# A change to a kernel

A Trainium2 kernel in Tile. Each change is traced through the code before it is run; then its result is given, and at the end why.

## The inputs

From the reference program:

~~~python
D_MODEL = 1024
BATCH = 1
SEQ = 1024
DEPTH = 1
DEC_BATCH = 1
DEC_SEQ = 64
PAST_LEN = 1024
CHUNK = 64
Q_BLOCK = 128
HEAD_DIM = 64
N_HEADS_A = 8
N_KV_A = 2
N_IDX_HEADS = 8
IDX_DIM = 64
TOPK_MAX = 256
N_HEADS_B = 8
MIX_WIDTH = (N_HEADS_A + N_HEADS_B) * HEAD_DIM
ROT_DIM = HEAD_DIM // 4
ROPE_THETA = 500000.0
D_FF = 2816
LN_EPS = 1e-5
ALPHA = (2.0 * DEPTH) ** 0.25
BETA = (8.0 * DEPTH) ** -0.25
COL_SIZES = (N_HEADS_A * HEAD_DIM, N_KV_A * HEAD_DIM, N_KV_A * HEAD_DIM,
             N_IDX_HEADS * IDX_DIM, IDX_DIM, N_IDX_HEADS,
             N_HEADS_B * HEAD_DIM, N_HEADS_B * HEAD_DIM, N_HEADS_B * HEAD_DIM, N_HEADS_B)
N_IN = sum(COL_SIZES)
kernel_name = "hybrid_dsa_fox_streaming_step"
_drawn_inputs = setup_inputs
def setup_inputs(seed: int = 0) -> dict:
    key = jax.random.key(seed)
    ks = jax.random.split(key, 24)
    f32 = jnp.float32
    nrm = lambda k, shape, scale: jax.random.normal(k, shape, f32) * scale
    cache_rows = (DEPTH, DEC_BATCH, PAST_LEN)
    return {
        "x_prompt": nrm(ks[0], (BATCH, SEQ, D_MODEL), 1.0),
        "x_sample": nrm(ks[1], (DEC_BATCH, DEC_SEQ, D_MODEL), 1.0),
        "cache_k_a": nrm(ks[2], cache_rows + (N_KV_A, HEAD_DIM), 1.0),
        "cache_v_a": nrm(ks[3], cache_rows + (N_KV_A, HEAD_DIM), 1.0),
        "cache_kidx_a": nrm(ks[4], cache_rows + (IDX_DIM,), 1.0),
        "cache_k_b": nrm(ks[5], cache_rows + (N_HEADS_B, HEAD_DIM), 1.0),
        "cache_v_b": nrm(ks[6], cache_rows + (N_HEADS_B, HEAD_DIM), 1.0),
        "cache_logf_b": jax.nn.log_sigmoid(jax.random.uniform(ks[7], cache_rows + (N_HEADS_B,), f32, 1.0, 5.0)
                                           + nrm(ks[8], cache_rows + (N_HEADS_B,), 1.0)),
        "w_in": nrm(ks[9], (DEPTH, D_MODEL, N_IN), D_MODEL ** -0.5),
        "b_f": jax.random.uniform(ks[10], (DEPTH, N_HEADS_B), f32, 1.0, 5.0),
        "w_out": nrm(ks[11], (DEPTH, MIX_WIDTH, D_MODEL), BETA * MIX_WIDTH ** -0.5),
        "ln1_g": 1.0 + nrm(ks[12], (DEPTH, D_MODEL), 0.05),
        "ln1_b": nrm(ks[13], (DEPTH, D_MODEL), 0.02),
        "ffn1_w_gate": nrm(ks[14], (DEPTH, D_MODEL, D_FF), D_MODEL ** -0.5),
        "ffn1_w_up": nrm(ks[15], (DEPTH, D_MODEL, D_FF), D_MODEL ** -0.5),
        "ffn1_w_down": nrm(ks[16], (DEPTH, D_FF, D_MODEL), BETA * D_FF ** -0.5),
        "ln2_g": 1.0 + nrm(ks[17], (DEPTH, D_MODEL), 0.05),
        "ln2_b": nrm(ks[18], (DEPTH, D_MODEL), 0.02),
        "ln3_g": 1.0 + nrm(ks[19], (DEPTH, D_MODEL), 0.05),
        "ln3_b": nrm(ks[20], (DEPTH, D_MODEL), 0.02),
        "ffn2_w_gate": nrm(ks[21], (DEPTH, D_MODEL, D_FF), D_MODEL ** -0.5),
        "ffn2_w_up": nrm(ks[22], (DEPTH, D_MODEL, D_FF), D_MODEL ** -0.5),
        "ffn2_w_down": nrm(ks[23], (DEPTH, D_FF, D_MODEL), BETA * D_FF ** -0.5),
    }
def setup_inputs(seed=0):
    import zlib
    import numpy as np
    out = dict(_drawn_inputs(seed))
    spreads = {}
    factors = {'cache_logf_b': 4.972, 'ln2_b': 2.862, 'ln3_b': 2.951}
    for name, (base, spread) in spreads.items():
        noise = np.random.default_rng([zlib.crc32(name.encode()), seed]).standard_normal(out[name].shape)
        drawn = base * np.exp(spread * noise) if base else spread * noise
        out[name] = __import__('jax').numpy.asarray(drawn.astype(out[name].dtype))
    for name, factor in factors.items():
        out[name] = (out[name] * factor).astype(out[name].dtype)
    return out
~~~

## The kernel

This version passes the check below. Parts that the changes do not touch are left out, as marked.

~~~python
from contextlib import ExitStack
import numpy as np
import concourse.bass as bass
import concourse.tile as tile
from concourse import mybir
from concourse._compat import with_exitstack
F32 = mybir.dt.float32
F32R = mybir.dt.float32r
F16 = mybir.dt.float16
I32 = mybir.dt.int32
AF = mybir.ActivationFunctionType
ALU = mybir.AluOpType
P = 128
D = 1024
KD = D // P
SEQ = 1024
DEC = 64
PAST = 1024
FF = 2816
NF = FF // P
NT = 9
GN = (384, 384, 320)
HD = 64
TOPK = 256
ALPHA = 2.0 ** 0.25
LN_EPS = 1e-5
NEG = -1.0e30
LOW = -3.0e38
BIG = 3.0e38
IDXW = 8.0 ** -0.5
C_QA, C_KA, C_VA, C_QI, C_KI, C_WI, C_QB, C_KB, C_VB, C_FB = (
    0, 512, 640, 768, 1280, 1344, 1352, 1864, 2376, 2888)
def rows_of(t):
    return P if t < 8 else DEC
@with_exitstack
def hybrid_step(ctx: ExitStack, tc: tile.TileContext, i, o):
    nc = tc.nc
    V, S, G, PE, DMA = nc.vector, nc.scalar, nc.gpsimd, nc.tensor, nc.sync
# ... lines 39 to 48 left out
    def w2(name):
        return i[name].rearrange("l a b -> (l a) b")
    cst = ctx.enter_context(tc.tile_pool(name="cst", bufs=1))
    xpool = ctx.enter_context(tc.tile_pool(name="xp", bufs=1))
    wp = ctx.enter_context(tc.tile_pool(name="wp", bufs=3))
    mp = ctx.enter_context(tc.tile_pool(name="mp", bufs=2))
    sp = ctx.enter_context(tc.tile_pool(name="sp", bufs=6))
    ps = ctx.enter_context(tc.tile_pool(name="ps", bufs=2, space=bass.MemoryType.PSUM))
    dp = ctx.enter_context(tc.tile_pool(name="dp", bufs=1, space=bass.MemoryType.DRAM))
    def big(name):
        return ps.tile([P, 1024], F32, tag="big", name=name, bufs=2)
    def sm(name):
        return ps.tile([P, 512], F32, tag="sm", name=name, bufs=4)
    ident = cst.tile([P, P], F32, name="ident")
    DMA.dma_start(ident, i["c_ident"])
    xh = [xpool.tile([P, KD, 384], F32R, name=f"xh{g}") for g in range(3)]
    xl = [xpool.tile([P, KD, 384 if g < 2 else 320], F32R, name=f"xl{g}") for g in range(3)]
    def f(ap):
        return ap.bitcast(F32)
    def split(hi, lo, src):
        S.copy(hi, src)
        V.tensor_tensor(lo, src, f(hi), ALU.subtract)
    def mm(out, lhsT, rhs, start, stop):
        PE.matmul(out, lhsT, rhs, start=start, stop=stop)
    def lhs(t, k):
        g, c = t // 3, (t % 3) * P
        hi = xh[g][:, k, c:c + P]
        return hi, (xl[g][:, k, c:c + P] if t < 8 else None)
    def to_xT(t, z):
        g, c, r = t // 3, (t % 3) * P, rows_of(t)
        for hf in range(2):
# ... lines 80 to 89 left out
    def wsplit(src, shape=None):
        st = wp.tile([P, 1024], F32, tag="st", name="wst")
        DMA.dma_start(st if shape is None else st.rearrange("p (a b) -> p a b", a=shape), src)
        wh = wp.tile([P, 1024], F32R, tag="wh", name="wh")
        wl = wp.tile([P, 1024], F32R, tag="wl", name="wl")
        split(wh, wl, st)
        return wh, wl
    def ffn_a(wg, wu, hT):
        for ff in range(NF):
# ... lines 99 to 115 left out
            for g in range(3):
                sg = mp.tile([P, 384], F32, tag="hsh", name="sg")
# ... lines 118 to 142 left out
    def h_split(hT):
        def get(g, k):
            n = GN[g]
            hh = mp.tile([P, 384], F32R, tag="hsh", name="hh")
            hl = mp.tile([P, 384], F32R, tag="hsl", name="hl")
            split(hh[:, :n], hl[:, :n], hT[g][:, k, :])
            if g == 2:
                G.tensor_copy(hh[:, 320:384], f(hl[:, 256:320]))
            return [(hh[:, j * P:(j + 1) * P], hl[:, j * P:(j + 1) * P] if 3 * g + j < 8 else None)
                    for j in range(3)]
        return get
    def layer_norm(t, z, acc, gt, bt):
        r = rows_of(t)
        for hf in range(2):
# ... lines 157 to 160 left out
        st = sp.tile([P, 2, 6], F32, tag="bst", name="bst")
        mv = sp.tile([P, 2], F32, tag="bmv", name="bmv")
        rs = sp.tile([P, 1], F32, tag="brs", name="brs")
        for hf in range(2):
            V.bn_stats(st[:r, hf, :], z[:r, hf * 512:(hf + 1) * 512])
        V.bn_aggr(mv[:r], st[:r])
        ve = sp.tile([P, 2], F32, tag="bve", name="bve")
# ... lines 168 to 176 left out
    def x_src(t):
        return x_p[t * P:(t + 1) * P, :] if t < 8 else x_s
    def load_gb(gt, bt, gn, bn):
        DMA.dma_start(gt, i[gn].to_broadcast([P, D]))
        DMA.dma_start(bt, i[bn].to_broadcast([P, D]))
    h1d = [dp.tile([P, D], F32, name=f"h1d{t}") for t in range(NT)]
    h2d = [dp.tile([P, D], F32, name=f"h2d{t}") for t in range(NT)]
    def ffn(wg, wu, wd, gn, bn, res, emit):
        with tc.tile_pool(name="hp", bufs=1) as hp:
            hT = [hp.tile([P, NF, GN[g]], F32, tag=f"hT{g}", name=f"hT{g}") for g in range(3)]
            ffn_a(wg, wu, hT)
            st = {}
            def pre(g):
                if g == 0:
                    zz = hp.tile([P, 8, D], F32, tag="hT0", name="zz")
                    st["zz"] = zz
                for j in range(3):
                    t = 3 * g + j
                    r = rows_of(t)
                    DMA.dma_start(st["zz"][:r, t % 6, :], res(t)[:r])
                if g == 0:
                    load_gb(st["zz"][:, 6, :], st["zz"][:, 7, :], gn, bn)
            def post(t, acc):
                z = st["zz"][:, t % 6, :]
                layer_norm(t, z, acc, st["zz"][:, 6, :], st["zz"][:, 7, :])
                emit(t, z)
            gemm_b(NF, h_split(hT), wd, pre, post)
    for t in range(NT):
        r = rows_of(t)
        xt = wp.tile([P, 1024], F32, tag="st", name="xt")
        DMA.dma_start(xt[:r], x_src(t))
        to_xT(t, xt)
    def emit1(t, z):
        r = rows_of(t)
        to_xT(t, z)
        DMA.dma_start(h1d[t][:r], z[:r])
    ffn(w2("ffn1_w_gate"), w2("ffn1_w_up"), w2("ffn1_w_down"), "ln1_g", "ln1_b", x_src, emit1)
    TT = SEQ + DEC
    qiT = [dp.tile([4, 2, P, P], F32, name=f"qiT{t}") for t in range(NT)]
    qaT = dp.tile([4, 2, P, TT], F32, name="qaT")
    qbT = dp.tile([4, 2, P, TT], F32, name="qbT")
    kaT = dp.tile([1, 2, P, TT], F32, name="kaT")
    kbT = dp.tile([4, 2, P, TT], F32, name="kbT")
    kacT = dp.tile([1, 2, P, PAST], F32, name="kacT")
    kbcT = dp.tile([4, 2, P, PAST], F32, name="kbcT")
    vaS = dp.tile([TT, 2, 2, HD], F32, name="vaS")
    vbS = dp.tile([TT, 8, 2, HD], F32, name="vbS")
    vacS = dp.tile([PAST, 2, 2, HD], F32, name="vacS")
    vbcS = dp.tile([PAST, 8, 2, HD], F32, name="vbcS")
    cumd_p = dp.tile([8, SEQ], F32, name="cumd_p")
    cumd_s = dp.tile([8, TT], F32, name="cumd_s")
    def oview(name, extra):
        return o[name].rearrange("l b s h d -> (l b s) (h d)" if extra else "l b s h -> (l b s) h")
    def out_rows(name_p, name_s, extra, t):
        if t < 8:
            return oview(name_p, extra)[t * P:(t + 1) * P, :]
        return oview(name_s, extra)
    OFF = {}
# ... lines 235 to 240 left out
    NSC = off
    ap_ = tc.tile_pool(name="att", bufs=1)
    att = ap_.__enter__()
    sc = att.tile([P, NSC], F32, name="sc")
    junk = att.tile([P, TT], F16, name="junk")
    csum = att.tile([P, TT], F16, name="csum")
    rope = att.tile([P, NT, 2, 8], F32, name="rope")
    DMA.dma_start(rope, i["c_rope"])
    caus = att.tile([P, P], F32, name="caus")
    DMA.dma_start(caus, i["c_causal"])
    causs = att.tile([P, DEC], F32, name="causs")
    DMA.dma_start(causs, i["c_causal_s"])
    chm = att.tile([P, 256], F32, name="chm")
    DMA.dma_start(chm, i["c_chunk"])
    fl = att.tile([P, NT, 32], F32, name="fl")
    G.memset(fl, 0.0)
    cq = att.tile([P, 8, 32], F32, name="cq")
    cqs = att.tile([P, 4], F32, name="cqs")
    bfb = att.tile([P, 8], F32, name="bfb")
    DMA.dma_start(bfb, i["b_f"].to_broadcast([P, 8]))
    pin_ = tc.tile_pool(name="pin", bufs=1)
    pin = pin_.__enter__()
    def rope_apply(t, ot, c0, nh):
        r = rows_of(t)
        v = ot[:r, c0:c0 + nh * HD].rearrange("p (h d) -> p h d", h=nh)
        x1, x2 = v[:, :, 0:8], v[:, :, 8:16]
        cosb = rope[:r, t, 0:1, :].to_broadcast([r, nh, 8])
        sinb = rope[:r, t, 1:2, :].to_broadcast([r, nh, 8])
        a = pin.tile([P, 4, 8], F32, tag="ra", name="ra", bufs=4)
        b = pin.tile([P, 4, 8], F32, tag="rb", name="rb", bufs=4)
        G.tensor_tensor(a[:r, :nh], x1, sinb, ALU.mult)
        G.tensor_tensor(b[:r, :nh], x2, sinb, ALU.mult)
        G.tensor_tensor(x1, x1, cosb, ALU.mult)
        G.tensor_tensor(x2, x2, cosb, ALU.mult)
        G.tensor_tensor(x1, x1, b[:r, :nh], ALU.subtract)
        G.tensor_tensor(x2, x2, a[:r, :nh], ALU.add)
    pend_h = []
    LAG = 2
    def flush(left=0):
        while len(pend_h) > 2 * left:
            pend_h.pop(0)()
    def load_w(c0, n, store, eng):
        def sp2(hi, lo, src):
            S.copy(hi, src)
            eng.tensor_tensor(lo, src, f(hi), ALU.subtract)
        if store == "w":
            us = []
            for u in range(2):
                st = wp.tile([P, 1024], F32, tag="st", name="wst")
                DMA.dma_start(st.rearrange("p (a b) -> p a b", a=4),
                              w_in[u * 512:(u + 1) * 512, c0:c0 + n].rearrange("(k p) c -> p k c", p=P))
                wh = wp.tile([P, 1024], F32R, tag="wh", name="wh")
                wl = wp.tile([P, 1024], F32R, tag="wl", name="wl")
                sp2(wh, wl, st)
                us.append((wh, wl))
            def wt(k):
                h, l = us[k // 4]
                s = slice((k % 4) * 256, (k % 4) * 256 + n)
                return h[:, s], l[:, s]
        else:
            iwh = pin.tile([P, KD, 328], F32R, tag="iwh", name="iwh")
            iwl = pin.tile([P, KD, 328], F32R, tag="iwl", name="iwl")
            for k0, kn in ((0, 3), (3, 3), (6, 2)):
                st = wp.tile([P, 1024], F32, tag="st", name="ist")
# ... lines 305 to 307 left out
            def wt(k):
                return iwh[:, k, :n], iwl[:, k, :n]
        return wt
    def in_proj(gi):
        c0, n, store, handle, hook = groups[gi][:5]
        if gi == 0:
            groups[0].append(load_w(c0, n, store, groups[0][5]))
        wt = groups[gi][6]
        for t in range(NT):
            r = rows_of(t)
            pt = sm(f"ip{c0}_{t}")
            for k in range(KD):
                hi, lo = lhs(t, k)
                a, b = wt(k)
                mm(pt[:, :n], hi, a, k == 0, False)
                mm(pt[:, :n], hi, b, False, lo is None and k == KD - 1)
                if lo is not None:
                    mm(pt[:, :n], lo, a, False, k == KD - 1)
            ot = pin.tile([P, 328], F32, tag="ot", name="ot", bufs=4)
            S.copy(ot[:r, :n], pt[:r, :n])
            if t == 8:
                o2 = pin.tile([P, 328], F32, tag="ot", name="o2", bufs=4)
                S.copy(o2[:r, :n], pt[64:128, :n])
                G.tensor_tensor(ot[:r, :n], o2[:r, :n], ot[:r, :n], ALU.add)
            if t == 2 and gi + 1 < len(groups):
                g2 = groups[gi + 1]
                g2.append(load_w(g2[0], g2[1], g2[2], g2[5]))
            flush(LAG)
            pend_h.append(lambda t=t, r=r, ot=ot: handle(t, r, ot))
            pend_h.append((lambda t=t: hook(t)) if hook is not None else (lambda: None))
    def tsplit(r, src, npair, scale, dst, c, cs, eng, name):
        pt = sm("ts" + name)
        for q in range(npair):
            PE.transpose(pt[:, q * r:(q + 1) * r], src[:r, c + q * P:c + (q + 1) * P], ident[:r, :r])
        w = npair * r
        hl = pin.tile([P, 2, 2, P], F32R, tag="hl", name="hl", bufs=2)
        hi, lo = hl[:, :npair, 0, :r], hl[:, :npair, 1, :r]
        pv = pt[:, :w].rearrange("p (a t) -> p a t", a=npair)
        S.activation(hi, pv, AF.Copy, scale=scale)
        if eng is V:
            V.scalar_tensor_tensor(lo, pv, scale, f(hi), ALU.mult, ALU.subtract)
        else:
            ft = pin.tile([P, 2, P], F32, tag="ft", name="ft", bufs=2)
            fv = ft[:, :npair, :r]
            S.activation(fv, pv, AF.Copy, scale=scale)
            G.tensor_tensor(lo, fv, f(hi), ALU.subtract)
        a0 = cs[0] // P
        DMA.dma_start(dst[a0:a0 + npair, :, :, cs[1]:cs[1] + r].rearrange("a s p t -> p (a s) t"),
                      f(hl[:, :npair, :, :r]).rearrange("p a s t -> p (a s) t"))
    def vsplit(r, src, nh, dst):
        vt = pin.tile([P, 4, 2, HD], F32R, tag="vt", name="vt", bufs=2)
        sv = src.rearrange("p (h d) -> p h d", h=nh)
        S.copy(vt[:r, :nh, 0, :], sv)
        G.tensor_tensor(vt[:r, :nh, 1, :], sv, f(vt[:r, :nh, 0, :]), ALU.subtract)
        DMA.dma_start(dst, f(vt[:r, :nh]))
    def h_qi(c):
        def h(t, r, ot):
            rope_apply(t, ot, 0, 4)
            tsplit(r, ot, 2, 1.0, qiT[t], 0, (c, 0), V, "qi")
        return h
    pidx_ = tc.tile_pool(name="pidx", bufs=1)
    pidx = pidx_.__enter__()
    kih = pidx.tile([P, TT], F32R, name="kih")
    kil = pidx.tile([P, TT], F32R, name="kil")
    kch = pidx.tile([P, PAST], F32R, name="kch")
    kcl = pidx.tile([P, PAST], F32R, name="kcl")
    wi_all = pidx.tile([P, NT, 8], F32, name="wi_all")
    def kdup(hi, lo, src):
        for c in (0, 64):
            S.copy(hi[c:c + 64], src)
            V.tensor_tensor(lo[c:c + 64], src, f(hi[c:c + 64]), ALU.subtract)
    def cached_kidx():
        kcd = pidx.tile([P, 8, HD], F32, tag="qs", name="kcd", bufs=2)
        DMA.dma_start(kcd, ck_i.rearrange("(a p) d -> p a d", p=P))
        for hf in range(2):
            pt = sm(f"kc{hf}")
            for q in range(4):
                PE.transpose(pt[:64, q * P:(q + 1) * P], kcd[:, 4 * hf + q, :], ident)
            cs = slice(hf * 512, (hf + 1) * 512)
            kdup(kch[:, cs], kcl[:, cs], pt[:64, :])
    def idx_scores(t):
        if t < 2:
            return
        r = rows_of(t)
        n = P * (t + 1)
        qs = pidx.tile([P, 8, P], F32R, tag="qs", name="qsi", bufs=2)
        for s in range(2):
            for c in ((0,) if t < 8 else (0, 64)):
                for hh in range(2):
                    DMA.dma_start(f(qs[64 * s:64 * s + 64, hh::2, c:c + r]),
                                  qiT[t][:, s, 64 * hh:64 * hh + 64, 0:r].rearrange("a d t -> d a t"))
        if t < 8:
            pieces = [(0, n, kih, kil, 0)]
        else:
            pieces = [(0, 1024, kch, kcl, 0), (1024, 64, kih, kil, 1024)]
        for d0, nn, kh_, kl_, s0 in pieces:
            dst = sc[:, OFF[t] + d0:OFF[t] + d0 + nn]
            for h in range(8):
                pq = big(f"iq{t}_{h}") if nn > 64 else sm(f"iq{t}_{h}_{d0}")
                for c in range(0, nn, 512):
                    w = min(512, nn - c)
                    mm(pq[:, c:c + w], qs[:, h, :], kh_[:, s0 + c:s0 + c + w], True, False)
                    mm(pq[:, c:c + w], qs[:, h, :], kl_[:, s0 + c:s0 + c + w], False, True)
                rt = wp.tile([P, 1024], F32, tag="st", name="rt")
                S.activation(rt[:, :nn], pq[:, :nn], AF.Relu)
                if h == 0:
                    V.tensor_scalar(dst, rt[:, :nn], wi_all[:, t, 0:1], None, ALU.mult)
                else:
                    V.scalar_tensor_tensor(dst, rt[:, :nn], wi_all[:, t, h:h + 1], dst, ALU.mult, ALU.add)
        if t < 8:
            G.memset(sc[0:64, OFF[t] + n - 64:OFF[t] + n], LOW)
    def h_ki(t, r, ot):
        rope_apply(t, ot, 0, 4)
        rope_apply(t, ot, 256, 1)
        DMA.dma_start(out_rows("new_kidx_p", "new_kidx_s", False, t), ot[:r, 256:320])
        tsplit(r, ot, 2, 1.0, qiT[t], 0, (256, 0), V, "qi")
        pk = sm(f"pk{t}")
        PE.transpose(pk[:64, :r], ot[:r, 256:320], ident[:r, :r])
        ks = slice(t * P, t * P + r)
        kdup(kih[:, ks], kil[:, ks], pk[:64, :r])
        for c in ((0,) if t < 8 else (0, 64)):
            V.tensor_scalar(wi_all[c:c + r, t, :], ot[:r, 320:328], IDXW, 0.125, ALU.mult, ALU.mult)
    entries = [(OFF[b], P * (b + 1)) for b in range(2, 8)] + [(OFF[8], TT)]
    NE = len(entries)
    def topk():
        cnt = att.tile([P, 8], F32, tag="cnt", name="cnt", bufs=1)
        ge = att.tile([P, 8], I32, tag="ge", name="ge", bufs=1)
        cur = att.tile([P, 8], I32, tag="cur", name="cur", bufs=1)
        cand = att.tile([P, 8], I32, tag="cand", name="cand", bufs=1)
        sgn = att.tile([P, 8], I32, tag="sgn", name="sgn", bufs=1)
        V.memset(cand, 0)
        V.memset(cur, 0)
        V.memset(cnt, 0.0)
        def count(op):
            for e, (of, n) in enumerate(entries):
                V.tensor_scalar(junk[:, :n], sc[:, of:of + n], cand[:, e:e + 1].bitcast(F32), None, op, ALU.add,
                                accum_out=cnt[:, e:e + 1])
        count(ALU.is_ge)
        V.tensor_scalar(sgn, cnt, float(TOPK), -1.0, ALU.is_lt, ALU.mult)
        V.tensor_scalar(cand, sgn, 1 << 30, None, ALU.bitwise_xor)
        for b in range(30, -1, -1):
            count(ALU.is_ge)
            V.tensor_scalar(ge, cnt, float(TOPK), None, ALU.is_ge)
            V.scalar_tensor_tensor(cur, ge, b, cur, ALU.logical_shift_left, ALU.bitwise_or)
            if b > 0:
                V.scalar_tensor_tensor(cand, cur, 1 << (b - 1), sgn, ALU.bitwise_or, ALU.bitwise_xor)
            else:
                V.tensor_tensor(cand, cur, sgn, ALU.bitwise_xor)
        count(ALU.is_gt)
        V.tensor_scalar(cnt, cnt, -1.0, float(TOPK), ALU.mult, ALU.add)
        for e, (of, n) in enumerate(entries):
            s = sc[:, of:of + n]
            th = cand[:, e:e + 1].bitcast(F32)
            V.tensor_scalar(junk[:, :n], s, th, None, ALU.is_equal)
            V.tensor_tensor_scan(csum[:, :n], junk[:, :n], junk[:, :n], 0.0, ALU.add, ALU.max)
            V.scalar_tensor_tensor(junk[:, :n], csum[:, :n], cnt[:, e:e + 1], junk[:, :n], ALU.is_le, ALU.mult)
            V.scalar_tensor_tensor(s, s, th, junk[:, :n], ALU.is_gt, ALU.add)
            V.tensor_scalar(s, s, -NEG, NEG, ALU.mult, ALU.add)
    def put(name, t, zc, ap):
        DMA.dma_start(out_rows(name + "_p", name + "_s", True, t)[:, zc:zc + ap.shape[1]], ap)
    def rows(d, t, h0, nh):
        return d[t * P:t * P + rows_of(t), h0:h0 + nh]
    def h_kb(half):
        def h(t, r, ot):
            put("new_k_b", t, half * 256, ot[:r, 0:256])
            tsplit(r, ot, 2, 1.0, kbT, 0, (half * 256, t * P), G, "kb")
        return h
    def h_qb(half):
        def h(t, r, ot):
            tsplit(r, ot, 2, 0.125, qbT, 0, (half * 256, t * P), G, "qb")
        return h
    def h_vb(half):
        def h(t, r, ot):
            put("new_v_b", t, half * 256, ot[:r, 0:256])
            vsplit(r, ot[:r, 0:256], 4, rows(vbS, t, 4 * half, 4))
            if half:
                G.tensor_tensor(fl[:r, t, 0:8], ot[:r, 256:264], bfb[:r], ALU.add)
        return h
    def h_qa(half):
        def h(t, r, ot):
            rope_apply(t, ot, 0, 4)
            tsplit(r, ot, 2, 0.125, qaT, 0, (half * 256, t * P), G, "qa")
        return h
    def h_kva(t, r, ot):
        rope_apply(t, ot, 0, 2)
        put("new_k_a", t, 0, ot[:r, 0:128])
        put("new_v_a", t, 0, ot[:r, 128:256])
        tsplit(r, ot, 1, 1.0, kaT, 0, (0, t * P), G, "ka")
        vsplit(r, ot[:r, 128:256], 2, rows(vaS, t, 0, 2))
    cached = {}
    def cached_load(a):
        rs_ = slice(a * P, (a + 1) * P)
        ck = pc.tile([P, 512], F32, tag="clk", name="clk")
        DMA.dma_start(ck.rearrange("p (h d) -> p h d", h=8), ck_b[rs_])
        cv = pc.tile([P, 512], F32, tag="clv", name="clv")
        DMA.dma_start(cv.rearrange("p (h d) -> p h d", h=8), cv_b[rs_])
        ca = pc.tile([P, 256], F32, tag="cla", name="cla")
        DMA.dma_start(ca[:, 0:128].rearrange("p (h d) -> p h d", h=2), ck_a[rs_])
        DMA.dma_start(ca[:, 128:256].rearrange("p (h d) -> p h d", h=2), cv_a[rs_])
        cached[a] = (ck, cv, ca)
    def cached_kv(t):
        if t < 8:
            cached_load(t)
        if t >= 1:
            a = t - 1
            rs_ = slice(a * P, (a + 1) * P)
            ck, cv, ca = cached.pop(a)
            for hf in range(2):
                tsplit(P, ck, 2, 1.0, kbcT, hf * 256, (hf * 256, a * P), G, "kbc")
                vsplit(P, cv[:, hf * 256:hf * 256 + 256], 4, vbcS[rs_, 4 * hf:4 * hf + 4])
            tsplit(P, ca, 1, 1.0, kacT, 0, (0, a * P), G, "kac")
            vsplit(P, ca[:, 128:256], 2, vacS[rs_])
    def log_sigmoid_cum():
        mul, add = ALU.mult, ALU.add
        a = plf.tile([P, NT, 8], F32, tag="ls_a", name="ls_a", bufs=1)
        e = plf.tile([P, NT, 8], F32, tag="ls_e", name="ls_e", bufs=1)
        q = plf.tile([P, NT, 8], F32, tag="ls_q", name="ls_q", bufs=1)
        x = fl[:, :, 0:8]
        V.scalar_tensor_tensor(a, x, -1.0, x, mul, ALU.max)
        S.activation(e, a, AF.Exp, scale=-1.0)
        V.tensor_scalar(q, e, 2.0, None, add)
        V.reciprocal(q, q)
        V.tensor_tensor(e, e, q, mul)
        V.tensor_tensor(q, e, e, mul)
        V.tensor_scalar(a, q, 1.0 / 17, 1.0 / 15, mul, add)
        for c in (13, 11, 9, 7, 5, 3):
            V.tensor_tensor(a, a, q, mul)
            V.tensor_scalar(a, a, 1.0 / c, None, add)
        V.tensor_tensor(a, a, q, mul)
        V.tensor_tensor(a, a, e, mul)
        V.tensor_tensor(a, a, e, add)
        V.tensor_scalar(x, x, 0.0, None, ALU.min)
        V.scalar_tensor_tensor(x, a, -2.0, x, mul, add)
        for t in range(NT):
            DMA.dma_start(out_rows("new_logf_p", "new_logf_s", False, t), fl[:rows_of(t), t, 0:8])
        cf = plf.tile([P, 8, 32], F32, name="cf")
        G.memset(cf, 0.0)
        DMA.dma_start(cf[:, :, 0:8], clf.rearrange("(a p) h -> p a h", p=P))
        lt = plf.tile([32, TT], F32, name="lt")
        cm = plf.tile([32, TT], F32, name="cm")
        for kind in range(2):
            src = fl if kind == 0 else cf
            for hf in range(2):
                pt = sm(f"lf{kind}_{hf}")
                for q4 in range(4):
                    PE.transpose(pt[:32, q4 * P:(q4 + 1) * P], src[:, 4 * hf + q4, :], ident)
                V.tensor_copy(lt[:, hf * 512:(hf + 1) * 512], pt[:32, :])
            n = SEQ
            if kind == 1:
                pt = sm("lf_n")
                PE.transpose(pt[:32, :DEC], fl[:DEC, 8, :], ident[:DEC, :DEC])
                V.tensor_copy(lt[:, SEQ:TT], pt[:32, :DEC])
                n = TT
            V.tensor_tensor_scan(cm[:, :n], lt[:, :n], lt[:, :n], 0.0, ALU.add, ALU.bypass)
            DMA.dma_start((cumd_p if kind == 0 else cumd_s), cm[:8, :n])
            if kind == 0:
                for hf in range(2):
                    pt = sm(f"cq{hf}")
                    for q4 in range(4):
                        b = 4 * hf + q4
                        PE.transpose(pt[:, q4 * 32:(q4 + 1) * 32], cm[:, b * P:(b + 1) * P], ident[:32, :32])
                    V.tensor_copy(cq[:, 4 * hf:4 * hf + 4, :].rearrange("p a b -> p (a b)"), pt[:, :128])
        for hh in range(2):
            for j in range(4):
                DMA.dma_start(cqs[64 * hh:64 * hh + 64, j:j + 1],
                              cumd_s[2 * j + hh:2 * j + hh + 1, SEQ:TT].rearrange("a b -> b a"))
    groups = [
        [C_QI, 256, "w", h_qi(0), None, V],
        [C_QI + 256, 328, "p", h_ki, None, V],
        [C_KB, 256, "w", h_kb(0), lambda t: idx_scores(t) if t < 5 else None, V],
        [C_VB + 256, 264, "p", h_vb(1), lambda t: idx_scores(5 + t // 2) if t % 2 == 0 and t < 8 else None, V],
        [C_VB, 256, "w", h_vb(0), None, G],
        [C_QB, 256, "p", h_qb(0), None, G],
        [C_KB + 256, 256, "w", h_kb(1), None, G],
        [C_QB + 256, 256, "p", h_qb(1), cached_kv, G],
        [C_QA, 256, "w", h_qa(0), None, G],
        [C_QA + 256, 256, "p", h_qa(1), None, G],
# ... lines 585 to 589 left out
        in_proj(gi)
    flush()
    pidx_.__exit__(None, None, None)
    plf_ = tc.tile_pool(name="plf", bufs=1)
    plf = plf_.__enter__()
    log_sigmoid_cum()
    plf_.__exit__(None, None, None)
    pc_ = tc.tile_pool(name="pc", bufs=3)
    pc = pc_.__enter__()
    for gi in range(5, 11):
        in_proj(gi)
    flush()
    pc_.__exit__(None, None, None)
    pin_.__exit__(None, None, None)
    pf_ = tc.tile_pool(name="pf", bufs=2)
    pf = pf_.__enter__()
    def trow(tT, s, row):
        return tT[row // P, s, row % P:row % P + HD, :]
    def make_k(tT, row, cT):
        kh = pf.tile([P, TT], F32R, tag="kh", name="kh")
        kl = pf.tile([P, TT], F32R, tag="kl", name="kl")
        for s, k in ((0, kh), (1, kl)):
            for c in (0, 64):
                if cT is None:
                    DMA.dma_start(f(k[c:c + 64, 0:SEQ]), trow(tT, s, row)[:, 0:SEQ])
                else:
                    DMA.dma_start(f(k[c:c + 64, 0:PAST]), trow(cT, s, row))
                    DMA.dma_start(f(k[c:c + 64, PAST:TT]), trow(tT, s, row)[:, SEQ:TT])
        return kh, kl
    def make_q(tT, row):
        qs = pf.tile([P, SEQ], F32R, tag="qs", name="qs")
        for s in range(2):
            DMA.dma_start(f(qs[64 * s:64 * s + 64, :]), trow(tT, s, row)[:, 0:SEQ])
        return qs
    def make_v(vS, h, vc):
        vs = pf.tile([P, NT, 2, HD], F32R, tag="vs", name="vs")
        DMA.dma_start(f(vs[:, 0:8]), (vS[0:SEQ] if vc is None else vc)[:, h].rearrange("(a p) s d -> p a s d", p=P))
        if vc is not None:
            DMA.dma_start(f(vs[:DEC, 8]), vS[SEQ:TT, h])
        return vs
    def vst(vs, kt):
        r = rows_of(kt)
        return vs[:r, kt, :, :].rearrange("p a b -> p (a b)")
    def softmax_tail(e, n, mx):
        su = sp.tile([P, 1], F32, tag="su", name="su")
        S.activation(e[:, :n], e[:, :n], AF.Exp, bias=mx, scale=-1.0, accum_out=su)
        V.reciprocal(su, su)
        G.tensor_scalar(e[:, :n], e[:, :n], su, 1.0, ALU.mult, ALU.mult)
    ecnt = [0]
    def e_tile():
        ecnt[0] += 1
        m = ecnt[0] % 9
        if m < 3:
            return pf.tile([P, 1024], F32, tag="e", name="e", bufs=3)
        return wp.tile([P, 1024], F32, tag="st" if m % 2 else "wh", name="e")
    def attn_soft(ht, qp, ops, bias):
        kh, kl, qs = ops["kh"], ops["kl"], ops["qs"]
        es = []
        for b in (2 * qp, 2 * qp + 1):
            n = P * (b + 1)
            pq = big(f"pq{ht}_{b}")
            for c in range(0, n, 512):
                w = min(512, n - c)
                mm(pq[:, c:c + w], qs[:, b * P:(b + 1) * P], kh[:, c:c + w], True, False)
                mm(pq[:, c:c + w], qs[:, b * P:(b + 1) * P], kl[:, c:c + w], False, True)
            e = e_tile()
            mx = sp.tile([P, 1], F32, tag="mx", name="mx")
            bi = bias(b, n, e)
            V.tensor_tensor_reduce(e[:, :n], pq[:, :n], bi, -1.0, BIG, ALU.add, ALU.min, mx)
            softmax_tail(e, n, mx)
            es.append(e)
        return es
    def attn_pv(ht, qp, ops, es):
        vs = ops["vs"]
        kx, pb = ht // 2, 64 * (ht % 2)
        acc = sm(f"acc{ht}_{qp}")
        b0, b1 = 2 * qp, 2 * qp + 1
        for k2 in range(0, b1 + 1, 2):
            last = k2 == b0
            pt = sm(f"pt{ht}_{qp}_{k2}")
            lst = [(es[0], k2), (es[1], k2)] + ([] if last else [(es[0], k2 + 1)]) + [(es[1], k2 + 1)]
            for m, (e, kt) in enumerate(lst):
                PE.transpose(pt[:, m * P:(m + 1) * P], e[:, kt * P:(kt + 1) * P], ident)
            w = len(lst) * P
            pp = wp.tile([P, 1024], F32R, tag="wl", name="pp")
# ... lines 675 to 682 left out
        tm = mp.tile([P, 384], F32, tag="hsh", name="tm")
# ... lines 684 to 692 left out
    def sample_soft(kx, kvs, q_src, bias):
        shared = kvs[0] is kvs[1]
        tT, row = q_src
        qs = pf.tile([P, 2, P], F32R, tag="qss", name="qss")
# ... lines 697 to 702 left out
        pq = big(f"sq{kx}")
# ... lines 704 to 710 left out
        e = pf.tile([P, TT], F32, tag="es", name="es", bufs=1)
        mx = sp.tile([P, 2], F32, tag="mx2", name="mx2")
# ... lines 713 to 718 left out
    def sample_pv(kx, kvs, e):
# ... lines 720 to 722 left out
        for k4 in range(0, NT, 4):
# ... lines 724 to 729 left out
            pp = wp.tile([P, 1024], F32R, tag="wl", name="spp")
            split(pp[:r, :w], pp[:r, 512:512 + w], pt[:r, :w])
            pps.append(pp)
        for h in ((0,) if shared else (0, 1)):
            n0, n1 = (0, 128) if shared else (64 * h, 64 * h + 64)
            for kt in range(NT):
                r, m, pp = rows_of(kt), kt % 4, pps[kt // 4]
                for hl in range(2):
                    mm(acc[:, n0:n1], vst(kvs[h][2], kt), pp[:r, hl * 512 + m * P + n0:hl * 512 + m * P + n1],
                       kt == 0 and hl == 0, kt == NT - 1 and hl == 1)
        tm = mp.tile([P, 384], F32, tag="hsh", name="stm")
        for h in range(2):
            pr = slice(64 * h, 64 * h + 64)
            S.copy(tm[pr, 0:64], acc[64:128, 64 * h:64 * h + 64])
            V.tensor_tensor(tm[pr, 0:64], acc[0:64, 64 * h:64 * h + 64], tm[pr, 0:64], ALU.add)
        split(xh[2][:, kx, 256:320], xl[2][:, kx, 256:320], tm[:, 0:64])
        G.tensor_copy(xh[2][:, kx, 320:384], f(xl[2][:, kx, 256:320]))
    def bias_b(h, cb):
        def bias(b, n, e):
            G.tensor_scalar(e[:, :n], cb[:, :n], -1.0, cq[:, b, h:h + 1], ALU.mult, ALU.add)
            G.tensor_tensor(e[:, n - P:n], e[:, n - P:n], caus, ALU.add)
            return e[:, :n]
        return bias
    def bias_a(b, n, e):
        if b >= 2:
            return sc[:, OFF[b]:OFF[b] + n]
        return chm[:, 256 - n:256]
    def prep_b(h):
        def prep(ops):
            ops["kh"], ops["kl"] = make_k(kbT, h * HD, None)
            ops["qs"] = make_q(qbT, h * HD)
            ops["vs"] = make_v(vbS, h, None)
            cb = pf.tile([P, TT], F32, tag="cb", name="cb")
            DMA.dma_start(cb[:, :SEQ], cumd_p[h:h + 1, :].to_broadcast([P, SEQ]))
            ops["bias"] = bias_b(h, cb)
        return prep
    kva = {}
    def prep_a(h):
        def prep(ops):
            kv = h // 4
            if h % 4 == 0:
                kva[kv] = make_k(kaT, kv * HD, None) + (make_v(vaS, kv, None),)
            ops["kh"], ops["kl"], ops["vs"] = kva[kv]
            ops["qs"] = make_q(qaT, h * HD)
            ops["bias"] = bias_a
        return prep
    def prep_bs(j):
        def prep(ops):
            kvs = []
            cb = pf.tile([P, TT], F32, tag="cb", name="cbs")
            for hh in range(2):
                h = 2 * j + hh
                kvs.append(make_k(kbT, h * HD, kbcT) + (make_v(vbS, h, vbcS),))
                DMA.dma_start(cb[64 * hh:64 * hh + 64, :], cumd_s[h:h + 1, :].to_broadcast([64, TT]))
            ops["kvs"] = kvs
            def bias(e):
                G.tensor_scalar(e, cb, -1.0, cqs[:, j:j + 1], ALU.mult, ALU.add)
                G.tensor_tensor(e[:, SEQ:TT], e[:, SEQ:TT], causs, ALU.add)
                return e
            ops["bias"] = bias
        return prep
    def prep_as(kv):
        def prep(ops):
            one = make_k(kaT, kv * HD, kacT) + (make_v(vaS, kv, vacS),)
            ops["kvs"] = (one, one)
            ops["bias"] = lambda e: sc[:, OFF[8]:OFF[8] + TT]
        return prep
    def u_prompt(ht, qp, ops):
        return (lambda: attn_soft(ht, qp, ops, ops["bias"]), lambda es: attn_pv(ht, qp, ops, es))
    def u_sample(kx, src, ops):
        return (lambda: sample_soft(kx, ops["kvs"], src, ops["bias"]), lambda e: sample_pv(kx, ops["kvs"], e))
    jobs = []
    for j in range(4):
# ... lines 803 to 805 left out
        ops = {}
        jobs.append((prep_bs(j), ops, [u_sample(4 + j, (qbT, 2 * j * HD), ops)]))
    for kv in range(2):
        for h in range(4 * kv, 4 * kv + 4):
            ops = {}
            jobs.append((prep_a(h), ops, [u_prompt(h, qp, ops) for qp in range(4)]))
        ops = {}
        jobs.append((prep_as(kv), ops, [u_sample(j, (qaT, 2 * j * HD), ops)
                                        for j in (2 * kv, 2 * kv + 1)]))
    AHEAD = 2
    NB_JOBS = 12
    flat = [(jn, un) for jn, (_, _, units) in enumerate(jobs) for un in range(len(units))]
    prepped = 0
    pend = []
    for fi, (jn, un) in enumerate(flat):
        look = flat[min(len(flat) - 1, fi + 2)][0]
        while prepped <= max(look, jn):
            jobs[prepped][0](jobs[prepped][1])
            prepped += 1
        if jn == NB_JOBS and un == 0:
            topk()
        soft, pv = jobs[jn][2][un]
        pend.append((pv, soft()))
        if len(pend) > AHEAD:
            p, es = pend.pop(0)
            p(es)
    for p, es in pend:
        p(es)
    pf_.__exit__(None, None, None)
    ap_.__exit__(None, None, None)
    with tc.tile_pool(name="pl", bufs=1) as pl:
        gt = pl.tile([P, D], F32, name="gt")
        bt = pl.tile([P, D], F32, name="bt")
        load_gb(gt, bt, "ln2_g", "ln2_b")
        zt = pl.tile([P, NT, D], F32, name="zt")
        def pre(g):
            for t in range(3 * g, 3 * g + 3):
                r = rows_of(t)
                DMA.dma_start(zt[:r, t, :], h1d[t][:r])
        def post(t, acc):
            z = zt[:, t, :]
            layer_norm(t, z, acc, gt, bt)
            to_xT(t, z)
            r = rows_of(t)
            DMA.dma_start(h2d[t][:r], z[:r])
# ... lines 851 to 853 left out
    def emit2(t, z):
        r = rows_of(t)
        DMA.dma_start(yp[t * P:(t + 1) * P, :] if t < 8 else ys, z[:r])
    ffn(w2("ffn2_w_gate"), w2("ffn2_w_up"), w2("ffn2_w_down"), "ln3_g", "ln3_b", lambda t: h2d[t], emit2)
_INS = ['x_prompt', 'x_sample', 'cache_k_a', 'cache_v_a', 'cache_kidx_a', 'cache_k_b', 'cache_v_b', 'cache_logf_b',
        'w_in', 'b_f', 'w_out', 'ln1_g', 'ln1_b', 'ffn1_w_gate', 'ffn1_w_up', 'ffn1_w_down',
        'ln2_g', 'ln2_b', 'ln3_g', 'ln3_b', 'ffn2_w_gate', 'ffn2_w_up', 'ffn2_w_down']
_OUTS = [('y_prompt', (1, 1024, 1024)), ('y_sample', (1, 64, 1024)),
# ... lines 862 to 873 left out
    causal = np.where(a[None, :] <= a[:, None], 0.0, NEG).astype(f32)
# ... lines 875 to 884 left out
def kernel(**inputs):
# ... lines 886 to 892 left out
    for name, a in arrays.items():
        i[name] = nc.dram_tensor(name, a.shape, mybir.dt.from_np(a.dtype), kind="ExternalInput").ap()
    for name, shape in _OUTS:
        o[name] = nc.dram_tensor(name, shape, F32, kind="ExternalOutput").ap()
# ... lines 897 to 901 left out
~~~

## The check

Each version is built for the chip and then run in the instruction-level simulator with its race detector on. The run must end, and the outputs must be finite and agree with the reference within bounds. A version can fail by a data race, a semaphore race, a deadlock, NaN or inf, wrong values, a read of memory that it has not written, or a refusal by the build. The simulator fills memory that was never written with NaN and refuses most reads of bytes that still belong to an earlier tile. Tile gives a tile its slot at its first write; tiles of one tag take their slots in the order in which the code first writes them, while other ready work may be reordered; a deadlock over slots is found when the kernel is built.

## Change 1, to the kernel above

~~~diff
--- before.py
+++ after.py
@@ -248,6 +248,10 @@
     DMA.dma_start(rope, i["c_rope"])
     caus = att.tile([P, P], F32, name="caus")
     DMA.dma_start(caus, i["c_causal"])
+    identr = att.tile([P, P], F32R, name="identr")
+    V.tensor_copy(identr, ident)
+    causr = att.tile([P, P], F32R, name="causr")
+    V.tensor_copy(causr, caus)
     causs = att.tile([P, DEC], F32, name="causs")
     DMA.dma_start(causs, i["c_causal_s"])
     chm = att.tile([P, 256], F32, name="chm")
@@ -276,6 +280,9 @@
         G.tensor_tensor(x2, x2, a[:r, :nh], ALU.add)
     pend_h = []
     LAG = 2
+    N1 = 20
+    hp_ = [pin]
+    hb = [2, 2]
     def flush(left=0):
         while len(pend_h) > 2 * left:
             pend_h.pop(0)()
@@ -340,14 +347,14 @@
         for q in range(npair):
             PE.transpose(pt[:, q * r:(q + 1) * r], src[:r, c + q * P:c + (q + 1) * P], ident[:r, :r])
         w = npair * r
-        hl = pin.tile([P, 2, 2, P], F32R, tag="hl", name="hl", bufs=2)
+        hl = hp_[0].tile([P, 2, 2, P], F32R, tag="hl", name="hl", bufs=hb[0])
         hi, lo = hl[:, :npair, 0, :r], hl[:, :npair, 1, :r]
         pv = pt[:, :w].rearrange("p (a t) -> p a t", a=npair)
         S.activation(hi, pv, AF.Copy, scale=scale)
         if eng is V:
             V.scalar_tensor_tensor(lo, pv, scale, f(hi), ALU.mult, ALU.subtract)
         else:
-            ft = pin.tile([P, 2, P], F32, tag="ft", name="ft", bufs=2)
+            ft = hp_[0].tile([P, 2, P], F32, tag="ft", name="ft", bufs=hb[1])
             fv = ft[:, :npair, :r]
             S.activation(fv, pv, AF.Copy, scale=scale)
             G.tensor_tensor(lo, fv, f(hi), ALU.subtract)
@@ -355,7 +362,7 @@
         DMA.dma_start(dst[a0:a0 + npair, :, :, cs[1]:cs[1] + r].rearrange("a s p t -> p (a s) t"),
                       f(hl[:, :npair, :, :r]).rearrange("p a s t -> p (a s) t"))
     def vsplit(r, src, nh, dst):
-        vt = pin.tile([P, 4, 2, HD], F32R, tag="vt", name="vt", bufs=2)
+        vt = hp_[0].tile([P, 4, 2, HD], F32R, tag="vt", name="vt", bufs=hb[1])
         sv = src.rearrange("p (h d) -> p h d", h=nh)
         S.copy(vt[:r, :nh, 0, :], sv)
         G.tensor_tensor(vt[:r, :nh, 1, :], sv, f(vt[:r, :nh, 0, :]), ALU.subtract)
@@ -429,32 +436,68 @@
             V.tensor_scalar(wi_all[c:c + r, t, :], ot[:r, 320:328], IDXW, 0.125, ALU.mult, ALU.mult)
     entries = [(OFF[b], P * (b + 1)) for b in range(2, 8)] + [(OFF[8], TT)]
     NE = len(entries)
+    on_act = (5, 6)
     def topk():
-        cnt = att.tile([P, 8], F32, tag="cnt", name="cnt", bufs=1)
-        ge = att.tile([P, 8], I32, tag="ge", name="ge", bufs=1)
-        cur = att.tile([P, 8], I32, tag="cur", name="cur", bufs=1)
-        cand = att.tile([P, 8], I32, tag="cand", name="cand", bufs=1)
-        sgn = att.tile([P, 8], I32, tag="sgn", name="sgn", bufs=1)
+        def st(name, dt):
+            return att.tile([P, 8], dt, tag=name, name=name, bufs=1)
+        cnt, kth, neg = st("cnt", F32), st("kth", F32), st("neg", F32)
+        ge, cur, cand, sgn, low, t16 = (st(n, I32) for n in ("ge", "cur", "cand", "sgn", "low", "t16"))
         V.memset(cand, 0)
         V.memset(cur, 0)
         V.memset(cnt, 0.0)
-        def count(op):
-            for e, (of, n) in enumerate(entries):
+        V.memset(kth, float(TOPK))
+        for e in on_act:
+            V.memset(kth[:, e:e + 1], float(2 * TOPK - 1 - entries[e][1]))
+        def count(op, es):
+            for e in es:
+                of, n = entries[e]
                 V.tensor_scalar(junk[:, :n], sc[:, of:of + n], cand[:, e:e + 1].bitcast(F32), None, op, ALU.add,
                                 accum_out=cnt[:, e:e + 1])
-        count(ALU.is_ge)
+        def count_act():
+            V.tensor_scalar(neg, cand.bitcast(F32), -1.0, None, ALU.mult)
+            for e in on_act:
+                of, n = entries[e]
+                S.activation(csum[:, :n], sc[:, of:of + n], AF.Sign, bias=neg[:, e:e + 1], scale=1.0,
+                             accum_out=cnt[:, e:e + 1])
+        every = range(NE)
+        by_dve = [e for e in every if e not in on_act]
+        count(ALU.is_ge, every)
         V.tensor_scalar(sgn, cnt, float(TOPK), -1.0, ALU.is_lt, ALU.mult)
         V.tensor_scalar(cand, sgn, 1 << 30, None, ALU.bitwise_xor)
+        yield
         for b in range(30, -1, -1):
-            count(ALU.is_ge)
-            V.tensor_scalar(ge, cnt, float(TOPK), None, ALU.is_ge)
+            if on_act:
+                count_act()
+            count(ALU.is_ge, by_dve)
+            V.tensor_tensor(ge, cnt, kth, ALU.is_ge)
             V.scalar_tensor_tensor(cur, ge, b, cur, ALU.logical_shift_left, ALU.bitwise_or)
             if b > 0:
                 V.scalar_tensor_tensor(cand, cur, 1 << (b - 1), sgn, ALU.bitwise_or, ALU.bitwise_xor)
-            else:
-                V.tensor_tensor(cand, cur, sgn, ALU.bitwise_xor)
-        count(ALU.is_gt)
+            yield
+        if on_act:
+            V.tensor_scalar(low, cur, 0xFFFF, None, ALU.bitwise_and)
+            V.tensor_scalar(low, low, 1.0, None, ALU.add)
+            V.tensor_scalar(t16, low, 16, None, ALU.logical_shift_right)
+            V.tensor_scalar(low, low, 0xFFFF, None, ALU.bitwise_and)
+            V.tensor_scalar(cand, cur, 16, None, ALU.logical_shift_right)
+            V.tensor_tensor(cand, cand, t16, ALU.add)
+            V.scalar_tensor_tensor(low, cand, 16, low, ALU.logical_shift_left, ALU.bitwise_or)
+            V.tensor_tensor(cand, low, sgn, ALU.bitwise_xor)
+            count(ALU.is_ge, on_act)
+            for e in on_act:
+                V.memset(kth[:, e:e + 1], float(TOPK))
+            V.tensor_tensor(ge, cnt, kth, ALU.is_ge)
+            for e in on_act:
+                c = slice(e, e + 1)
+                V.copy_predicated(cur[:, c], ge[:, c], low[:, c])
+            yield
+        V.tensor_tensor(cand, cur, sgn, ALU.bitwise_xor)
+        V.tensor_scalar(t16, cand, 0x7F800000, None, ALU.bitwise_and)
+        V.tensor_scalar(kth, t16.bitcast(F32), 0.0, None, ALU.is_gt)
+        V.tensor_tensor(cand.bitcast(F32), cand.bitcast(F32), kth, ALU.mult)
+        count(ALU.is_gt, every)
         V.tensor_scalar(cnt, cnt, -1.0, float(TOPK), ALU.mult, ALU.add)
+        yield
         for e, (of, n) in enumerate(entries):
             s = sc[:, of:of + n]
             th = cand[:, e:e + 1].bitcast(F32)
@@ -462,7 +505,8 @@
             V.tensor_tensor_scan(csum[:, :n], junk[:, :n], junk[:, :n], 0.0, ALU.add, ALU.max)
             V.scalar_tensor_tensor(junk[:, :n], csum[:, :n], cnt[:, e:e + 1], junk[:, :n], ALU.is_le, ALU.mult)
             V.scalar_tensor_tensor(s, s, th, junk[:, :n], ALU.is_gt, ALU.add)
-            V.tensor_scalar(s, s, -NEG, NEG, ALU.mult, ALU.add)
+            G.tensor_scalar(s, s, -NEG, NEG, ALU.mult, ALU.add)
+            yield
     def put(name, t, zc, ap):
         DMA.dma_start(out_rows(name + "_p", name + "_s", True, t)[:, zc:zc + ap.shape[1]], ap)
     def rows(d, t, h0, nh):
@@ -540,33 +584,34 @@
         V.scalar_tensor_tensor(x, a, -2.0, x, mul, add)
         for t in range(NT):
             DMA.dma_start(out_rows("new_logf_p", "new_logf_s", False, t), fl[:rows_of(t), t, 0:8])
-        cf = plf.tile([P, 8, 32], F32, name="cf")
+        cf = plf.tile([P, 8, 32], F32, name="cf", bufs=1)
         G.memset(cf, 0.0)
         DMA.dma_start(cf[:, :, 0:8], clf.rearrange("(a p) h -> p a h", p=P))
-        lt = plf.tile([32, TT], F32, name="lt")
-        cm = plf.tile([32, TT], F32, name="cm")
+        last = plf.tile([32, 2], F32, name="last", bufs=1)
+        V.memset(last, 0.0)
+        yield
         for kind in range(2):
             src = fl if kind == 0 else cf
-            for hf in range(2):
-                pt = sm(f"lf{kind}_{hf}")
-                for q4 in range(4):
-                    PE.transpose(pt[:32, q4 * P:(q4 + 1) * P], src[:, 4 * hf + q4, :], ident)
-                V.tensor_copy(lt[:, hf * 512:(hf + 1) * 512], pt[:32, :])
-            n = SEQ
-            if kind == 1:
-                pt = sm("lf_n")
-                PE.transpose(pt[:32, :DEC], fl[:DEC, 8, :], ident[:DEC, :DEC])
-                V.tensor_copy(lt[:, SEQ:TT], pt[:32, :DEC])
-                n = TT
-            V.tensor_tensor_scan(cm[:, :n], lt[:, :n], lt[:, :n], 0.0, ALU.add, ALU.bypass)
-            DMA.dma_start((cumd_p if kind == 0 else cumd_s), cm[:8, :n])
-            if kind == 0:
-                for hf in range(2):
-                    pt = sm(f"cq{hf}")
-                    for q4 in range(4):
-                        b = 4 * hf + q4
-                        PE.transpose(pt[:, q4 * 32:(q4 + 1) * 32], cm[:, b * P:(b + 1) * P], ident[:32, :32])
-                    V.tensor_copy(cq[:, 4 * hf:4 * hf + 4, :].rearrange("p a b -> p (a b)"), pt[:, :128])
+            for c in range(4 if kind == 0 else 5):
+                pt = sm(f"lf{kind}_{c}")
+                n = 256 if c < 4 else DEC
+                if c < 4:
+                    for q in range(2):
+                        PE.transpose(pt[:32, q * P:(q + 1) * P], src[:, 2 * c + q, :], ident)
+                else:
+                    PE.transpose(pt[:32, :DEC], fl[:DEC, 8, :], ident[:DEC, :DEC])
+                lt = mp.tile([32, 384], F32, tag="hsl", name="lt")
+                cm = mp.tile([32, 384], F32, tag="hsl", name="cm")
+                V.tensor_copy(lt[:, :n], pt[:32, :n])
+                V.tensor_tensor_scan(cm[:, :n], lt[:, :n], lt[:, :n], last[:, kind:kind + 1], ALU.add, ALU.bypass)
+                V.tensor_copy(last[:, kind:kind + 1], cm[:, n - 1:n])
+                DMA.dma_start((cumd_p if kind == 0 else cumd_s)[:, c * 256:c * 256 + n], cm[:8, :n])
+                yield
+                if kind == 0:
+                    pt = sm(f"cq{c}")
+                    for q in range(2):
+                        PE.transpose(pt[:, q * 32:(q + 1) * 32], cm[:, q * P:(q + 1) * P], ident[:32, :32])
+                    V.tensor_copy(cq[:, 2 * c:2 * c + 2, :].rearrange("p a b -> p (a b)"), pt[:, :64])
         for hh in range(2):
             for j in range(4):
                 DMA.dma_start(cqs[64 * hh:64 * hh + 64, j:j + 1],
@@ -577,8 +622,8 @@
         [C_KB, 256, "w", h_kb(0), lambda t: idx_scores(t) if t < 5 else None, V],
         [C_VB + 256, 264, "p", h_vb(1), lambda t: idx_scores(5 + t // 2) if t % 2 == 0 and t < 8 else None, V],
         [C_VB, 256, "w", h_vb(0), None, G],
-        [C_QB, 256, "p", h_qb(0), None, G],
-        [C_KB + 256, 256, "w", h_kb(1), None, G],
+        [C_QB, 256, "p", h_qb(0), lambda t: next(lsg, None), G],
+        [C_KB + 256, 256, "w", h_kb(1), lambda t: next(lsg, None), G],
         [C_QB + 256, 256, "p", h_qb(1), cached_kv, G],
         [C_QA, 256, "w", h_qa(0), None, G],
         [C_QA + 256, 256, "p", h_qa(1), None, G],
@@ -590,12 +635,17 @@
         in_proj(gi)
     flush()
     pidx_.__exit__(None, None, None)
-    plf_ = tc.tile_pool(name="plf", bufs=1)
-    plf = plf_.__enter__()
-    log_sigmoid_cum()
-    plf_.__exit__(None, None, None)
-    pc_ = tc.tile_pool(name="pc", bufs=3)
+    pc_ = tc.tile_pool(name="pc", bufs=2)
     pc = pc_.__enter__()
+    plf = pc
+    hp_[0] = pc
+    hb[0] = 3
+    hb[1] = 2
+    lsg = log_sigmoid_cum()
+    next(lsg)
+    tk = topk()
+    for _ in range(N1):
+        next(tk)
     for gi in range(5, 11):
         in_proj(gi)
     flush()
@@ -630,10 +680,11 @@
     def vst(vs, kt):
         r = rows_of(kt)
         return vs[:r, kt, :, :].rearrange("p a b -> p (a b)")
+    last_act, last_dve = [], []
     def softmax_tail(e, n, mx):
         su = sp.tile([P, 1], F32, tag="su", name="su")
-        S.activation(e[:, :n], e[:, :n], AF.Exp, bias=mx, scale=-1.0, accum_out=su)
-        V.reciprocal(su, su)
+        last_act[:] = [S.activation(e[:, :n], e[:, :n], AF.Exp, bias=mx, scale=-1.0, accum_out=su).ins]
+        last_dve[:] = [V.reciprocal(su, su).ins]
         G.tensor_scalar(e[:, :n], e[:, :n], su, 1.0, ALU.mult, ALU.mult)
     ecnt = [0]
     def e_tile():
@@ -651,7 +702,10 @@
             for c in range(0, n, 512):
                 w = min(512, n - c)
                 mm(pq[:, c:c + w], qs[:, b * P:(b + 1) * P], kh[:, c:c + w], True, False)
-                mm(pq[:, c:c + w], qs[:, b * P:(b + 1) * P], kl[:, c:c + w], False, True)
+                diag = ops["causal"] and c + w == n
+                mm(pq[:, c:c + w], qs[:, b * P:(b + 1) * P], kl[:, c:c + w], False, not diag)
+                if diag:
+                    mm(pq[:, n - P:n], identr, causr, False, True)
             e = e_tile()
             mx = sp.tile([P, 1], F32, tag="mx", name="mx")
             bi = bias(b, n, e)
@@ -747,7 +801,6 @@
     def bias_b(h, cb):
         def bias(b, n, e):
             G.tensor_scalar(e[:, :n], cb[:, :n], -1.0, cq[:, b, h:h + 1], ALU.mult, ALU.add)
-            G.tensor_tensor(e[:, n - P:n], e[:, n - P:n], caus, ALU.add)
             return e[:, :n]
         return bias
     def bias_a(b, n, e):
@@ -762,6 +815,7 @@
             cb = pf.tile([P, TT], F32, tag="cb", name="cb")
             DMA.dma_start(cb[:, :SEQ], cumd_p[h:h + 1, :].to_broadcast([P, SEQ]))
             ops["bias"] = bias_b(h, cb)
+            ops["causal"] = True
         return prep
     kva = {}
     def prep_a(h):
@@ -772,6 +826,7 @@
             ops["kh"], ops["kl"], ops["vs"] = kva[kv]
             ops["qs"] = make_q(qaT, h * HD)
             ops["bias"] = bias_a
+            ops["causal"] = False
         return prep
     def prep_bs(j):
         def prep(ops):
@@ -814,6 +869,8 @@
                                         for j in (2 * kv, 2 * kv + 1)]))
     AHEAD = 2
     NB_JOBS = 12
+    PER = 0.8
+    steps = 0.0
     flat = [(jn, un) for jn, (_, _, units) in enumerate(jobs) for un in range(len(units))]
     prepped = 0
     pend = []
@@ -823,9 +880,15 @@
             jobs[prepped][0](jobs[prepped][1])
             prepped += 1
         if jn == NB_JOBS and un == 0:
-            topk()
+            for _ in tk:
+                pass
         soft, pv = jobs[jn][2][un]
         pend.append((pv, soft()))
+        steps += PER
+        while steps >= 1.0:
+            steps -= 1.0
+            with tc.issue_after(last_dve[0]), tc.issue_after(last_act[0]):
+                next(tk, None)
         if len(pend) > AHEAD:
             p, es = pend.pop(0)
             p(es)
~~~

### Trace

1. The diff in order, without judgement.
 - `identr`, `causr`: two F32R [P,P] tiles in `att`, copied by the Vector engine.
 - `N1`, `hp_`, `hb`: tags `hl`, `ft`, `vt` can move from `pin` to `pc`.
 - `topk` becomes a generator. Entries 5 and 6 are counted by ScalarE `Sign` into `csum`, with new tiles `kth`, `neg`, `low`, `t16`. The last affine step moves to GpSimd.
 - `log_sigmoid_cum` becomes a generator over 256-column chunks, with `lt`/`cm` in `mp` tag `hsl` and a carry `last`.
 - Hooks of groups 5 and 6 step it. `pc` drops to two buffers and serves as `plf`.
 - `attn_soft` adds the causal mask by a third matmul, and `bias_b` loses its add.
 - The job loop steps `topk` under `issue_after`.

2. Space while `pidx` is open, in bytes per partition. `cst` 512, `xp` 36864+34816=71680, `wp` 36864, and `mp` 6144 give 115200. If the hidden OFF lines pack the entries, `sc` has 5312 columns, or 21248. `att` was then about 30368 and is now 31520. `pin` is 1024+20992+5248+4096+2048+4096=37504. `pidx` is 8704+8192+288+8192=25376. The total is 209600. Seven visible `sp` tags at six buffers, padded, add about 1536, giving 211136 against about 212,800. It fits on the printed lines; hidden `mp` tags cannot be added.

3. Space in later phases. `pc` holds 10240 for cached rows, 12288 for `hl`/`ft`/`vt`, 864 for the `ls_` tiles, 1024 for `cf` and a small `last`. That is about 24.4 KB, below the 25376 of `pidx`. `pf` shows 17408+8192+9216+12288+8704+2048+4352=62208. On 146720 this is 208928, plus `sp` 210464. It fits too.

4. Can `hsl` deadlock with two slots? Chunk 0 writes `lt`, then `cm`. After the yield, the transposes read `cm`, and only then does chunk 1 write its `lt`, in the slot of the old `lt`, whose last reader is the scan. The new `cm` follows the old transposes. No cycle appears. The carry starts at zero for both columns, and chunk c=4 uses 64 columns and writes 1024:1088.

5. Does that generator finish? One step runs before `in_proj(5)`; nine chunk yields and the closing `cqs` transfers need ten more. Groups 5 and 6 supply eighteen hooks. `plf = pc` is bound before the first `next`. For the cached tiles, t=1 loads 1 and pops 0, and t=2 loads 2 into slot 0. Two buffers suffice.

6. Mask matmul. For b=4, n=640: the piece at c=512 has w=128 and `diag` true, and the added output is 512:640. For b=0 it is 0:128. Each lies inside its piece's bank. `identr.T @ causr` gives the mask. The start flag belongs only to the first matmul of the piece, so the add accumulates. The Trainium skill's PSUM page says `last_mm` has no effect on hardware, so the columns outside the diagonal are complete. Values near -1e30 stay finite. `causal` is set by both prompt preparations.

7. Sign count. The sum is 2*gt + eq - n, compared with 511 - n. With eq=0 or 1 this is exactly ge >= 256. With more ties it can reject the true threshold T, and the search then ends at T-1. The carry block builds `cur+1`: low half plus 1, carry by 16, high half at most 32768, all below 2^24 and thus exact. `count(ALU.is_ge, on_act)` then accepts it through `copy_predicated`. The search is right for entries 5 and 6.

8. Denormal thresholds become zero through `kth`, consistent with scores that tie at zero. The new scratch output `csum` is written before the scan reuses it, and both uses name the tile, so Tile orders the engines.

9. Is every column of the state meaningful? There are seven entries, yet tiles have eight columns. Column 7 of `cnt` is memset to 0.0 and never counted. `V.tensor_scalar(sgn, cnt, float(TOPK), -1.0, ALU.is_lt, ALU.mult)` makes `sgn` -1 there. `cand` is ~(1<<30), 0xBFFFFFFF, finite. `ge` stays 0, so `cur` stays 0 and `cand` is ~(1<<b) as b falls. At b=23 it is 0xFF7FFFFF, the most negative finite value. At b=22 it is 0xFFBFFFFF: exponent all ones, mantissa nonzero, a NaN.

10. Who reads column 7 as float? The old kernel reads `cand[:, e:e + 1].bitcast(F32)` only for e=0..6, and otherwise with integer operations. The new `V.tensor_scalar(neg, cand.bitcast(F32), -1.0, None, ALU.mult)` reads all eight columns, so at b=22 it takes a NaN and writes one in `neg[:, 7]`. This is on every partition and schedule: the first step plus b=30..12 are the twenty `N1` steps, before projection 5.

11. Is it repeated, and does it reach an output? At the end `cand` column 7 is 0xFFFFFFFF; `t16` is 0x7F800000, read as infinity; `kth` is 1; and the multiply makes NaN again. `neg[:, e:e+1]` is used only for 5 and 6, and the final loop for 0..6, so no output receives it. The question is only whether the simulator objects to NaN inside an instruction. The printed constants `LOW`, `BIG` and `NEG` are all kept finite.

12. Stepping and queues. Total yields are 1+31+1+1+7=41; 20 are used early. At 0.8 per unit the remainder is drained by the `for _ in tk` loop at latest, before `bias_a` reads `sc`. `issue_after` names instructions of the soft just traced, earlier in program order, so no cycle forms. GpSimd's affine is SBUF only.

13. Weighing. Hidden OFF, job and sample lines were not judged. The arithmetic, slots and mask hold on the printed code. The one certain irregularity is the NaN made in `neg` column 7 at b=22, which precedes everything possible later. If only final outputs are tested, the version would pass, and the riskiest new access, `cm` read after a yield, is closed by the next `lt` following its transposes. The forecast leans to a NaN found on the way, with a large share left to a pass.

Verdict before the run: it produces NaN or inf (chance of passing: 42 in 100).

### Result

The version produced NaN or inf.

~~~text
NonfiniteError: cand_8630 has 128 nan elements, 12.5%
~~~

## Trying a fix

Step 10 found it: the `neg` line's float read of all of `cand`. The message's 128 NaN elements are 12.5% of 128 x 8, exactly one column, the uncounted column 7. Step 11's closing multiply repeats it. Both need only the `NE` columns that have an entry.

~~~diff
--- before.py
+++ after.py
@@ -455,5 +455,5 @@
                                 accum_out=cnt[:, e:e + 1])
         def count_act():
-            V.tensor_scalar(neg, cand.bitcast(F32), -1.0, None, ALU.mult)
+            V.tensor_scalar(neg[:, :NE], cand[:, :NE].bitcast(F32), -1.0, None, ALU.mult)
             for e in on_act:
                 of, n = entries[e]
@@ -494,6 +494,6 @@
         V.tensor_tensor(cand, cur, sgn, ALU.bitwise_xor)
         V.tensor_scalar(t16, cand, 0x7F800000, None, ALU.bitwise_and)
-        V.tensor_scalar(kth, t16.bitcast(F32), 0.0, None, ALU.is_gt)
-        V.tensor_tensor(cand.bitcast(F32), cand.bitcast(F32), kth, ALU.mult)
+        V.tensor_scalar(kth[:, :NE], t16[:, :NE].bitcast(F32), 0.0, None, ALU.is_gt)
+        V.tensor_tensor(cand[:, :NE].bitcast(F32), cand[:, :NE].bitcast(F32), kth[:, :NE], ALU.mult)
         count(ALU.is_gt, every)
         V.tensor_scalar(cnt, cnt, -1.0, float(TOPK), ALU.mult, ALU.add)
~~~

Every float view of `cand` and `t16` now stops at column 6. The counted columns search for real scores, so their candidates should stay finite. `neg` column 7 is unwritten but unread, since `Sign` takes only columns 5 and 6. No slot or byte count changes. The remaining risk is a fault that the early stop hid: the chunked scan, the mask matmul or the interleaved steps. The traced arithmetic and order of those favour a pass. Chance of passing: 85 in 100.

The patched version passed the check.

The pass confirms that no NaN read of `cand` is left, and that the scan, the mask matmul and the interleaved steps hold in the simulator; the patched version was not run on a chip. The patch keeps column 7 out of the float operations, though its NaN bit pattern still stands in `cand`. By the code no output depended on that column, so the patch removes what the check refuses and changes no result. "Both need only the `NE` columns" is too wide for the negation, which needs only columns 5 and 6, the two that `Sign` reads. The later hunk was not tested alone.

## Why change 1 failed

The case turns on the checker's rule, which comes from the message: a NaN operand read as float can fail the run even where no output receives it. The message names the tile and not the instruction; the negation is the first whole-tile float read. By the code, column 7 feeds no count, predicated copy or final mask. Before the change, the same unused column went through integer operations, and the only float reads of `cand` were those of the counted columns.

The trace in hindsight. Steps 9 and 10 decided it, and they hold; step 11 also found the second float use, which the patched version narrows as well. The doubt left open in steps 11 and 13, whether a NaN inside an instruction fails the run although no output receives it, is settled for this read by the message: it does. The pass of the patched version also supports the slot, mask and Sign-count reasoning in the simulator. Step 2 noted hidden `mp` tags and step 13 hidden OFF, job and sample lines.

To carry over. When a change adds a whole-tile float operation on integer search state, work out the bits in the padding columns round by round. A column that no result uses can still hold a NaN pattern and fail the check.
